# Final RMSNorm tail of the second sequence: transposes, squares, scaling and stores rearranged to overlap the last gate steps

A Trainium2 kernel in raw Bass, reviewed for correctness before it was run.

## The reference

~~~python
import jax, jax.numpy as jnp
from jax import lax
import numpy as np
D_MODEL = 1024
BATCH = 1
SEQ = 512
DEPTH = 1
DEC_BATCH = 1
DEC_SEQ = 512
PAST_LEN = 128
MIX_WIDTH = D_MODEL
MLA_WIDTH = MIX_WIDTH // 2
POOL_WIDTH = MIX_WIDTH - MLA_WIDTH
N_HEADS = 8
QK_NOPE_DIM = 64
QK_ROPE_DIM = 32
QK_HEAD_DIM = QK_NOPE_DIM + QK_ROPE_DIM
V_HEAD_DIM = MLA_WIDTH // N_HEADS
Q_LORA_RANK = D_MODEL // 4
KV_LORA_RANK = D_MODEL // 8
ROPE_THETA = 10000.0
Q_BLOCK = 128
POOL_WINDOWS = (2, 4, 8, 16)
N_POOL_GROUPS = len(POOL_WINDOWS)
POOL_GROUP_DIM = POOL_WIDTH // N_POOL_GROUPS
IN_WIDTH = Q_LORA_RANK + KV_LORA_RANK + QK_ROPE_DIM + POOL_WIDTH
D_FF = 2816
CONV_WIDTH = 3
PLE_DIM = 256
EPS = 1e-6
kernel_name = 'hybrid_mla_pool_encoder'
def _rmsnorm(x, g):
    xf = x.astype(jnp.float32)
    y = xf * lax.rsqrt(jnp.mean(xf * xf, axis=-1, keepdims=True) + EPS)
    return (y * g.astype(jnp.float32)).astype(x.dtype)
def _rope_tables(seq_len, dim, dtype):
    inv = 1.0 / (ROPE_THETA ** (np.arange(0, dim, 2, dtype=np.float32) / dim))
    ang = np.arange(seq_len, dtype=np.float32)[:, None] * inv[None, :]
    emb = np.concatenate([ang, ang], axis=-1)
    return jnp.asarray(np.cos(emb), dtype), jnp.asarray(np.sin(emb), dtype)
def _rope(x, cos, sin):
    half = x.shape[-1] // 2
    rot = jnp.concatenate([-x[..., half:], x[..., :half]], axis=-1)
    return x * cos + rot * sin
def _attend(q_nope, q_rope, k_nope, k_rope, v):
    B, S, H, dn = q_nope.shape
    nb = S // Q_BLOCK
    scale = QK_HEAD_DIM ** -0.5
    def block(args):
        qn, qr = args
        s = jnp.einsum('bqhd,bkhd->bhqk', qn, k_nope) + jnp.einsum('bqhd,bkd->bhqk', qr, k_rope)
        pr = jax.nn.softmax(s.astype(jnp.float32) * scale, axis=-1).astype(v.dtype)
        return jnp.einsum('bhqk,bkhd->bqhd', pr, v)
    qn_b = q_nope.reshape(B, nb, Q_BLOCK, H, dn).transpose(1, 0, 2, 3, 4)
    qr_b = q_rope.reshape(B, nb, Q_BLOCK, H, QK_ROPE_DIM).transpose(1, 0, 2, 3, 4)
    out = lax.map(block, (qn_b, qr_b))
    return out.transpose(1, 0, 2, 3, 4).reshape(B, S, H * V_HEAD_DIM)
def _multiscale_pool(u, pool_w, pool_scale):
    B, S, C = u.shape
    uf = u.astype(jnp.float32)
    cs = jnp.concatenate([jnp.zeros((B, 1, C), jnp.float32), jnp.cumsum(uf, axis=1)], axis=1)
    t = np.arange(S)
    means = []
    for g, w in enumerate(POOL_WINDOWS):
        lo = np.clip(t - w // 2, 0, S)
        hi = np.clip(t - w // 2 + w, 0, S)
        c = cs[:, :, g * POOL_GROUP_DIM:(g + 1) * POOL_GROUP_DIM]
        cnt = jnp.asarray((hi - lo).astype(np.float32))[None, :, None]
        means.append((c[:, hi] - c[:, lo]) / cnt)
    pooled = jnp.stack(means, axis=2)
    diff = (pooled - uf.reshape(B, S, N_POOL_GROUPS, POOL_GROUP_DIM)).astype(u.dtype)
    mixed = jnp.einsum('bsgc,gcd->bsgd', diff, pool_w).reshape(B, S, C)
    return mixed * pool_scale
def _dwconv3(h, conv_w, conv_b):
    hp = jnp.pad(h, ((0, 0), (1, 1), (0, 0)))
    return hp[:, :-2] * conv_w[0] + h * conv_w[1] + hp[:, 2:] * conv_w[2] + conv_b
def _layer(x, p, norm1, w_in, q_a_norm, w_q_b, kv_a_norm, w_kv_b, pool_w, pool_scale, w_out,
           norm2, w_up, conv_w, conv_b, w_down, norm3, w_ple_gate, b_ple_gate, w_ple_proj):
    B, S, _ = x.shape
    h = _rmsnorm(x, norm1) @ w_in
    o1 = Q_LORA_RANK
    o2 = o1 + KV_LORA_RANK
    o3 = o2 + QK_ROPE_DIM
    c_q, c_kv, k_rope, u = h[..., :o1], h[..., o1:o2], h[..., o2:o3], h[..., o3:]
    q = jnp.einsum('bsr,rhd->bshd', _rmsnorm(c_q, q_a_norm), w_q_b)
    kv = jnp.einsum('bsr,rhd->bshd', _rmsnorm(c_kv, kv_a_norm), w_kv_b)
    q_nope, q_rope = q[..., :QK_NOPE_DIM], q[..., QK_NOPE_DIM:]
    k_nope, v = kv[..., :QK_NOPE_DIM], kv[..., QK_NOPE_DIM:]
    cos, sin = _rope_tables(S, QK_ROPE_DIM, x.dtype)
    q_rope = _rope(q_rope, cos[:, None, :], sin[:, None, :])
    k_rope = _rope(k_rope, cos, sin)
    attn = _attend(q_nope, q_rope, k_nope, k_rope, v)
    pool = _multiscale_pool(u, pool_w, pool_scale)
    x = x + jnp.concatenate([attn, pool], axis=-1) @ w_out
    up = _dwconv3(_rmsnorm(x, norm2) @ w_up, conv_w, conv_b)
    gate, val = up[..., :D_FF], up[..., D_FF:]
    x = x + (jax.nn.silu(gate) * val) @ w_down
    g = jax.nn.sigmoid(_rmsnorm(x, norm3) @ w_ple_gate + b_ple_gate)
    x = x + (p @ w_ple_proj) * g
    return x
def _trunk(x, p, norm1, w_in, q_a_norm, w_q_b, kv_a_norm, w_kv_b, pool_w, pool_scale, w_out,
           norm2, w_up, conv_w, conv_b, w_down, norm3, w_ple_gate, b_ple_gate, w_ple_proj, final_norm):
    for i in range(DEPTH):
        x = _layer(x, p[i], norm1[i], w_in[i], q_a_norm[i], w_q_b[i], kv_a_norm[i], w_kv_b[i],
                   pool_w[i], pool_scale[i], w_out[i], norm2[i], w_up[i], conv_w[i], conv_b[i],
                   w_down[i], norm3[i], w_ple_gate[i], b_ple_gate[i], w_ple_proj[i])
    return _rmsnorm(x, final_norm)
def setup_inputs(seed: int = 0) -> dict:
    key = jax.random.key(seed)
    ks = jax.random.split(key, 24)
    f32 = jnp.float32
    def nrm(k, shape, fan_in):
        return jax.random.normal(k, shape, f32) * (fan_in ** -0.5)
    def gain(k, shape):
        return 1.0 + 0.05 * jax.random.normal(k, shape, f32)
    L = DEPTH
    return {
        'x_prompt': jax.random.normal(ks[0], (BATCH, SEQ, D_MODEL), f32),
        'x_sample': jax.random.normal(ks[1], (DEC_BATCH, DEC_SEQ, D_MODEL), f32),
        'p_prompt': jax.random.normal(ks[2], (DEPTH, BATCH, SEQ, PLE_DIM), f32),
        'p_sample': jax.random.normal(ks[3], (DEPTH, DEC_BATCH, DEC_SEQ, PLE_DIM), f32),
        'norm1': gain(ks[4], (L, D_MODEL)),
        'w_in': nrm(ks[5], (L, D_MODEL, IN_WIDTH), D_MODEL),
        'q_a_norm': gain(ks[6], (L, Q_LORA_RANK)),
        'w_q_b': nrm(ks[7], (L, Q_LORA_RANK, N_HEADS, QK_HEAD_DIM), Q_LORA_RANK),
        'kv_a_norm': gain(ks[8], (L, KV_LORA_RANK)),
        'w_kv_b': nrm(ks[9], (L, KV_LORA_RANK, N_HEADS, QK_NOPE_DIM + V_HEAD_DIM), KV_LORA_RANK),
        'pool_w': nrm(ks[10], (L, N_POOL_GROUPS, POOL_GROUP_DIM, POOL_GROUP_DIM), POOL_GROUP_DIM),
        'pool_scale': gain(ks[11], (L, POOL_WIDTH)),
        'w_out': nrm(ks[12], (L, MIX_WIDTH, D_MODEL), MIX_WIDTH),
        'norm2': gain(ks[13], (L, D_MODEL)),
        'w_up': nrm(ks[14], (L, D_MODEL, 2 * D_FF), D_MODEL),
        'conv_w': nrm(ks[15], (L, CONV_WIDTH, 2 * D_FF), CONV_WIDTH),
        'conv_b': 0.02 * jax.random.normal(ks[16], (L, 2 * D_FF), f32),
        'w_down': nrm(ks[17], (L, D_FF, D_MODEL), D_FF),
        'norm3': gain(ks[18], (L, D_MODEL)),
        'w_ple_gate': nrm(ks[19], (L, D_MODEL, D_MODEL), D_MODEL),
        'b_ple_gate': 0.02 * jax.random.normal(ks[20], (L, D_MODEL), f32),
        'w_ple_proj': nrm(ks[21], (L, PLE_DIM, D_MODEL), PLE_DIM),
        'final_norm': gain(ks[22], (D_MODEL,)),
    }
def reference(x_prompt, x_sample, p_prompt, p_sample, norm1, w_in, q_a_norm, w_q_b, kv_a_norm, w_kv_b,
              pool_w, pool_scale, w_out, norm2, w_up, conv_w, conv_b, w_down, norm3, w_ple_gate,
              b_ple_gate, w_ple_proj, final_norm):
    y_prompt = _trunk(x_prompt, p_prompt, norm1, w_in, q_a_norm, w_q_b, kv_a_norm, w_kv_b, pool_w,
                      pool_scale, w_out, norm2, w_up, conv_w, conv_b, w_down, norm3, w_ple_gate,
                      b_ple_gate, w_ple_proj, final_norm)
    y_sample = _trunk(x_sample, p_sample, norm1, w_in, q_a_norm, w_q_b, kv_a_norm, w_kv_b, pool_w,
                      pool_scale, w_out, norm2, w_up, conv_w, conv_b, w_down, norm3, w_ple_gate,
                      b_ple_gate, w_ple_proj, final_norm)
    return (y_prompt, y_sample)
_drawn_inputs = setup_inputs
def setup_inputs(seed=0):
    import zlib
    import numpy as np
    out = dict(_drawn_inputs(seed))
    spreads = {}
    factors = {'q_a_norm': 8.0,
     'kv_a_norm': 8.0,
     'conv_b': 18.047,
     'norm3': 200.0,
     'b_ple_gate': 200.0,
     'pool_scale': 8.0,
     'norm2': 6.879,
     'p_prompt': 2.794,
     'p_sample': 2.796,
     'w_ple_gate': 3.976,
     'w_ple_proj': 2.785}
    for name, (base, spread) in spreads.items():
        noise = np.random.default_rng([zlib.crc32(name.encode()), seed]).standard_normal(out[name].shape)
        drawn = base * np.exp(spread * noise) if base else spread * noise
        out[name] = __import__('jax').numpy.asarray(drawn.astype(out[name].dtype))
    for name, factor in factors.items():
        out[name] = (out[name] * factor).astype(out[name].dtype)
    return out
~~~

## The kernel before

This version passed the check below.

Parts that the change does not touch are left out, as marked.

~~~python
from contextlib import ExitStack
import numpy as np
import concourse.bass as bass
from concourse import mybir
F32 = mybir.dt.float32
F32R = mybir.dt.float32r
ACT = mybir.ActivationFunctionType
ALU = mybir.AluOpType
AX_X = mybir.AxisListType.X
P = 128
D = 1024
S = 512
NSEQ = 2
KT = D // P
TT = S // P
Q_RANK, KV_RANK, ROPE, NOPE, V_DIM, HEADS = 256, 128, 32, 64, 64, 8
HEAD = NOPE + ROPE
POOL_WINDOWS = (2, 4, 8, 16)
PAD = 8
UB = S + 2 * PAD
FF = 2816
FT = FF // P
NPAIR = FT // 2
EPS = 1e-6
LINE = 16
N1 = 4 * 2 * FT
N2, N3, GQ = N1 + KT, N1 + 2 * KT, N1 + 3 * KT
GKV, PSC, BG = GQ + 2, GQ + 3, GQ + 7
NPAR = BG + KT
T_IN, T_POOL, T_ATT, T_OUT = 0, 6, 9, 17
POOL_TILE = {3: 2, 2: 3, 1: 4, 0: 7}
MIX_BANK = (6, 7, 4, 5, 6, 7, 6, 7)
T_UP = T_OUT + NSEQ * KT
T_DN = T_UP
NU = 7 * NPAIR
T_GATE = T_DN + NU
DN_G = (0, None, 2, None, None, 1, None)
DN_S = (None, 1, None, 2, 0, None, 3)
DN_W = ((0, 0), None, (1, 0), None, None, None, (1, 1))
DN_T = (None, 3, None, 1, 0, 2, None)
DN_FRESH = (0, 1, 4)
DN_ADD = ((1, 4), (1, 0), (0, 4), (0, 4), (0, 0), (1, 4))
# ... lines 43 to 46 left out
ACT_TURNED = (1, 3, 5, 7, 9)
ACT_SQUARES = 5
BANK = {"1": 0, "2": 0, "6": 1, "7": 1, "4": 1, "5": 2, "3": 2}
FRESH = ("1", "6", "5")
STEADY = ("1", "6", "5", "2", "7", "3", "4")
UP_SLOT = {"1": 0, "6": 1, "5": 2, "2": 3, "7": 0, "3": 1, "4": 2}
UP_COUNT = {"2": 1, "1": 2, "6": 3, "5": 4, "7": 5, "3": 6, "4": 7}
ENTRY = ("1", "5", "6", "2", "7", "3", "4")
PIECE = {"1": 0, "2": 4, "b": 8, "3": 12, "5": 16, "6": 20, "7": 24, "4": 28}
WHOLE_DONE = (1, 2, 4, 8)
def encoder(nc, x, p_in, w, y, consts):
    with ExitStack() as ctx:
        def sb(name, shape, dt=F32):
            return ctx.enter_context(nc.sbuf_tensor(name, shape, dt))
        def sem(name):
            return ctx.enter_context(nc.semaphore(name))
        par = sb("par", [P, LINE * -(-NPAR // LINE)])
        XT = sb("XT", [P, NSEQ * KT * S])
        XH = sb("XH", [P, NSEQ, KT, S], F32R)
        XL = sb("XL", [P, NSEQ, KT, S], F32R)
        XS = (1, 0)
        xt = XT[:, :].rearrange("p (s k t) -> p s k t", s=NSEQ, k=KT)
        R = sb("R", [P, NSEQ, S])
        ident = sb("ident", [P, P])
        ones = sb("ones", [P, P])
        WR = sb("WR", [P, 2, KT, P])
        WH = sb("WH", [P, 2, KT, P], F32R)
        WL = sb("WL", [P, 2, KT, P], F32R)
        diag = sb("diag", [P, TT, P])
        edge = sb("edge", [P, 4, 2 * PAD])
        V_COL, R_COL, SSX, NB, FS, FV, FR, HALF, CP = 0, 40, 80, 88, 100, 116, 124, 132, 140
        RS, RC = FS, FV
        col = sb("col", [P, LINE * -(-(CP + 32) // LINE)])
        SF = sb("SF", [P, LINE * -(-5124 // LINE)])
        with ExitStack() as tail:
            TL = tail.enter_context(nc.sbuf_tensor("TL", [P, 14 * D], F32))
        GHL = sb("GHL", [P, 2, 2, NSEQ, S], F32R)
        WDHL = sb("WDHL", [P, 2, 2, D], F32R)
        CHL = sb("CHL", [P, 2, 3, NSEQ, S], F32R)
        RB = sb("RB", [P, S])
        xtok = [v.rearrange("p (a d) -> p a d", a=TT) for v in (SF[:, 0:TT * D], TL[:, 0:TT * D])]
        prow = XT[:, 4096 - 512:4096].rearrange("p (a d) -> p a d", a=4)
        SQ = SF[:, 0:1024].rearrange("p (s t) -> p s t", s=NSEQ)
        SQT = SF[:, 1024:1536]
# ... lines 91 to 94 left out
        PD = XT[:, 0:4096].rearrange("p (s g t) -> p s g t", s=NSEQ, g=4)
        cs = XT[:, 4096:7168].rearrange("p (c s t) -> p c s t", c=3, s=NSEQ)
        PT = XT[:, :].rearrange("p (a k q) -> p a k q", a=4, k=TT)
        PB = [SF[:, 0:512], SF[:, 512:1024], SF[:, 4608:5120]]
        VB = [v.rearrange("p (k d) -> p k d", d=P) for v in (SF[:, 3072:4096], SF[:, 1536:2560])]
        QF = R
        QTMP = SQT
        DR = [SF[:, 2560:3072], diag[:, :, :].rearrange("p t q -> p (t q)")]
        QH, QL = GHL[:, 0], GHL[:, 1]
        KH = WDHL[:, 0].rearrange("p s (h t) -> p s h t", h=2)
        KL = WDHL[:, 1].rearrange("p s (h t) -> p s h t", h=2)
        AR = TL[:, 12 * D:14 * D].rearrange("p (a t) -> p a t", a=4)
        M1C = TL[:, 4 * D:6 * D].rearrange("p (a t) -> p a t", a=4)
        SB = XT[:, 0:4 * S].rearrange("p (a t) -> p a t", a=4)
        TB = XT[:, 4 * S:8 * S].rearrange("p (a t) -> p a t", a=4)
        SG = SF[:, 0:2048].rearrange("p (f s t) -> p f s t", f=2, s=NSEQ)
        CV = SF[:, 2048:3072].rearrange("p (s t) -> p s t", s=NSEQ)
        M5C = SF[:, 3072:4096].rearrange("p (f t) -> p f t", f=2)
        E1 = SF[:, 4096:5120].rearrange("p (f t) -> p f t", f=2)
        RAW = [WR, TL[:, 12 * D:14 * D].rearrange("p (a k m) -> p a k m", a=2, k=KT)]
# ... lines 115 to 133 left out
        flat_w = WDHL[:, :, :, :].rearrange("p a c t -> p a (c t)").rearrange("p a (k t) -> p a k t", k=4)
        MOVE = {"1": (XH[:, 0, 0:4], XL[:, 0, 0:4]), "2": (XH[:, 0, 4:8], XL[:, 0, 4:8]),
                "5": (XH[:, 1, 0:4], XL[:, 1, 0:4]), "3": (XH[:, 1, 4:8], XL[:, 1, 4:8]),
                "b": (flat_c[:, 0], flat_c[:, 1]),
                "6": (flat_g[:, 0], flat_g[:, 1]), "7": (flat_w[:, 0], flat_w[:, 1]), "4": (flat_c[:, 0], flat_c[:, 1])}
        RAWE = TL[:, 0:2 * D].rearrange("p (a k m) -> p a k m", a=2, k=KT)
        EWH, EWL = (WDHL[:, a].rearrange("p v (k m) -> p v k m", k=KT) for a in range(2))
        PTS = TL[:, 10 * D:12 * D].rearrange("p (a t) -> p a t", a=4)
        PTR = SF[:, 2048:4096].rearrange("p (a t) -> p a t", a=4)
        GH, GL = flat_g[:, 0], flat_g[:, 1]
        sq3 = [SF[:, 2052:2564], SF[:, 2564:3076]]
        ptok = TL[:, 8 * D:10 * D].rearrange("p (s t d) -> p s t d", s=NSEQ, t=TT)
        PLR = SF[:, 3076:3588].rearrange("p (a k m) -> p a k m", a=2, k=2)
        GZ = SF[:, 3588:4612].rearrange("p (a t) -> p a t", a=2)
        GS = [SF[:, 4612:5124], SF[:, 1540:2052]]
        PLH = WDHL[:, 0].rearrange("p k (a m) -> p a k m", m=P)
        PLL = WDHL[:, 1].rearrange("p k (a m) -> p a k m", m=P)
        PH, PL = (CHL[:, :, :, :, :].rearrange("p a c s t -> p (a c s t)")[:, b * D:(b + 2) * D].rearrange("p (k s t) -> p k s t", k=2, s=NSEQ)
                  for b in (0, 2))
        gain_row = TL[:, 0:D]
        OT = TL[:, D:4 * D].rearrange("p (a d) -> p a d", a=3)
        ps = [ctx.enter_context(nc.psum_tensor(f"ps{b}", [P, 512], F32)) for b in range(8)]
        xt_dram = nc.dram_tensor("xt_scratch", (P, NSEQ * KT * S), F32, kind="Internal").ap()
        pt_dram = nc.dram_tensor("pt_scratch", (P, 4 * S), F32, kind="Internal").ap()
        g_dram = nc.dram_tensor("g_scratch", (P, 3 * NPAIR * S), F32, kind="Internal").ap().rearrange("p (j c) -> p j c", j=3)
        s_dram = nc.dram_tensor("s_scratch", (P, NPAIR * 4 * S), F32, kind="Internal").ap()
        t_dram = nc.dram_tensor("t_scratch", (P, NPAIR * 4 * S), F32, kind="Internal").ap()
        ident_in, norm1_in, gains_in, taps_in, tabs_in, edge_in, row_in = (sem(n) for n in (
            "ident_in", "norm1_in", "gains_in", "taps_in", "tabs_in", "edge_in", "row_in"))
        lane_in = [sem(f"lane_in{i}") for i in range(2 * TT)]
        x_in, wd_in, g_in = lane_in, lane_in[:4], lane_in[4:]
        win_in = [sem(f"win_in{i}") for i in range(2)]
        ring_in = [sem(f"ring_in{i}") for i in range(2)]
        poolw_in, wq_in, wkv_in = sem("poolw_in"), sem("wq_in"), sem("wkv_in")
        ple_in = [sem(f"ple_in{i}") for i in range(2)]
        p_in_sem = sem("p_tokens_in")
        g_out = [sem(f"g_out{i}") for i in range(2)]
        s_sum, s_out, t_in, t_sum, t_out = (sem(n) for n in ("s_sum", "s_out", "t_in", "t_sum", "t_out"))
        xt_spilled = [sem(f"xt_spilled{i}") for i in range(2)]
        xt_back = [sem(f"xt_back{i}") for i in range(4)]
        out_done = [sem(f"out_done{i}") for i in range(3)]
        w_hi, w_lo, rot_done = sem("w_hi"), sem("w_lo"), sem("rot_done")
        consts_set, par_tr, par_copied = sem("consts_set"), sem("par_tr"), sem("par_copied")
# ... lines 177 to 201 left out
        tap1, tap0, conv_done, silu_done, g_ready = (sem(n) for n in (
            "tap1", "tap0", "conv_done", "silu_done", "g_ready"))
        cp_ready = sem("cp_ready")
        g_hi, g_lo, dn_tile, dn_ready, dn_free = (sem(n) for n in ("g_hi", "g_lo", "dn_tile", "dn_ready", "dn_free"))
        x3_sq, p_tr_ready, p_hi, p_lo = (sem(n) for n in ("x3_sq", "p_tr_ready", "p_hi", "p_lo"))
        pl_hi, pl_lo = sem("pl_hi"), sem("pl_lo")
        gate_ready, ple_ready, gz_ready, sig_ready, gp_ready, x4_ready = (sem(n) for n in (
            "gate_ready", "ple_ready", "gz_ready", "sig_ready", "gp_ready", "x4_ready"))
        f_tr, f_sq, f_sum, f_v, f_r, f_out = (sem(n) for n in ("f_tr", "f_sq", "f_sum", "f_v", "f_r", "f_out"))
        block = ctx.enter_context(nc.Block())
        def slot(n):
            return (n if n < T_GATE else n + 1) % 2
        def d_slot(n):
            return (n + 3) % 4
        def unit_done(n):
            p, k = divmod(n, NPAIR)
            return (dn_ready, 4 * p + 4) if k == NPAIR - 1 else (dn_tile, n - p + 1)
        def x_bank(u):
            return ps[(4, 5, 6, 2, 3)[u % 5]]
        def f_bank(g):
            return ps[[2, 3, 6, 7, 2, 3, 6, 7, 2, 3, 6, 7, 0, 1, 4, 5][g]]
        def mm3(pe, out, wh, wl, xh, xl, first, last, skip=False):
            pe.matmul(out, wh, xh, start=first, stop=False, skip_group_check=skip)
            pe.matmul(out, wh, xl, start=False, stop=False, skip_group_check=skip)
            return pe.matmul(out, wl, xh, start=False, stop=last, skip_group_check=skip)
        def p_buf(v):
            return PB[v % 3]
        def s_bank(v):
            return ps[(2, 3, 1)[v % 3]]
        def kv_place(i):
            return (slot(T_ATT), 5) if i == 0 else (slot(T_ATT + 1), 0)
        def split_kv_hi(act, i, free, count):
            a, b = kv_place(i)
            act.wait_ge(free, count)
            act.activation(WH[:, a, b:b + 2, :].rearrange("p c (h d) -> p h c d", h=2),
                           WR[:, a, b:b + 2, :].rearrange("p h (c d) -> p h c d", c=2), ACT.Copy).then_inc(w_hi, 1)
        def split_kv_lo(dve, i, count):
            a, b = kv_place(i)
            dve.wait_ge(w_hi, count + 1)
            for c in range(2):
                hi, lo = (v[:, a, b + c, :].rearrange("p (h d) -> p h d", h=2) for v in (WH, WL))
                ins = dve.tensor_tensor(lo, WR[:, a, b:b + 2, c * NOPE:(c + 1) * NOPE], hi.bitcast(F32), ALU.subtract)
            ins.then_inc(w_lo, 1)
        def split_w_hi(act, n, free, count, cols=KT, base=0):
            if free is not None:
                act.wait_ge(free, count)
            act.activation(WH[:, slot(n), base:cols, :], WR[:, slot(n), base:cols, :], ACT.Copy).then_inc(w_hi, 1)
        def split_w_lo(dve, n, count, cols=KT, base=0):
            dve.wait_ge(w_hi, count + 1)
            dve.tensor_tensor(WL[:, slot(n), base:cols, :], WR[:, slot(n), base:cols, :],
                              WH[:, slot(n), base:cols, :].bitcast(F32), ALU.subtract).then_inc(w_lo, 1)
        def diff_pair(q):
            g, s = 3 - q // 2, q % 2
# ... lines 255 to 298 left out
        def _(sp):
            sp.dma_start(ident[:, :], consts["ident"]).then_inc(ident_in, 16)
            cols_in = [320, 256, 416 + 3 * P, 416 + 2 * P, 416 + P, 0, None, 128, 416]
            def load_x(s, q):
                cols = slice(q * 2 * P, (q + 1) * 2 * P)
                sp.dma_start(xtok[s][:, :, cols], x[s].rearrange("(t p) d -> p t d", p=P)[:, :, cols]).then_inc(x_in[s * TT + q], 16)
            def first_in(n):
                sp.dma_start(WR[:, n, :, :], wtile(w["w_in"][:, cols_in[n]:cols_in[n] + P])).then_inc(win_in[n], 16)
# ... lines 307 to 477 left out
            for n in range(4, NU):
# ... lines 479 to 499 left out
                if n == 8:
                    sp.wait_ge(conv_done, 4 * FT)
                    sp.wait_ge(pt_out, 16)
                    sp.dma_start(SF[:, 2048:4096], pt_dram).then_inc(p_in_sem, 16)
            def store(s):
                for t in range(TT):
                    g = s * TT + t
                    sp.wait_ge(f_out, 2 * (g + 1))
                    sp.dma_start(y[s][t * P:(t + 1) * P, :], OT[:, g % 3, :]).then_inc(out_done[g % 3], 16)
            def gate_load(k):
                m, n = k % KT, T_GATE + k
                sp.wait_ge(w_lo, n - 1 if k else n - 2)
                sp.dma_start(WR[:, slot(n), :, :], wtile(w["w_ple_gate"][:, m * P:(m + 1) * P])).then_inc(ring_in[slot(n)], 16)
            def ple_load(k):
                m = k % KT
                if k >= 2:
                    sp.wait_ge(pl_lo, k - 1)
                else:
                    sp.wait_ge(p_lo, 4)
                sp.dma_start(PLR[:, k % 2], wtile(w["w_ple_proj"][:, m * P:(m + 1) * P])).then_inc(ple_in[k % 2], 16)
            for k in range(NSEQ * KT):
                gate_load(k)
                ple_load(k)
                if k == KT:
                    sp.wait_ge(dn_ready, 28)
                    sp.dma_start(gain_row, w["final_norm"].partition_broadcast(P)).then_inc(row_in, 16)
                if k == NSEQ * KT - 3:
                    store(0)
            store(1)
            for a in range(3):
                sp.wait_ge(out_done[a], 16 * ((NSEQ * TT + 2 - a) // 3))
        @block.tensor
        def _(pe):
            def x_unit(u):
                s, f = divmod(u, KT)
                pe.wait_ge(x_in[s * TT + f // 2], 16)
                if u >= 5:
                    pe.wait_ge(x_split, u - 4)
                b = x_bank(u)
                for t in range(TT):
                    ins = pe.transpose(b[:, t * P:(t + 1) * P], xtok[s][:, t, f * P:(f + 1) * P], ident[:, :])
                ins.then_inc(x_tr, 1)
            def in_tile(a, s, kts=range(KT), fresh=False):
                n = a + (a >= T_POOL)
                for k in kts:
                    if fresh:
                        pe.wait_ge(x_split, s * KT + k + 1)
                    ins = mm3(pe, ps[2 * (a % 2) + s][:, :], WH[:, slot(n), k, :], WL[:, slot(n), k, :],
                              XH[:, s, k, :], XL[:, s, k, :], k == 0, k == KT - 1)
                    if k == KT - 1:
                        ins.then_inc(acc_ready, 1)
            def mix(q):
# ... lines 552 to 573 left out
            pe.wait_ge(norm1_in, 16)
            pe.transpose(ps[7][:, 0:KT], prow[0:KT, 3, :], ident[0:KT, 0:KT]).then_inc(par_tr, 1)
            def unread(count):
                for _ in range(count):
# ... lines 578 to 588 left out
            rest = NPAR - N2
            pe.transpose(ps[7][:, 256:256 + rest], prow[0:rest, 2, :], ident[0:rest, 0:rest]).then_inc(par_tr, 1)
            pe.wait_ge(w_lo, 1)
            for k in range(KT):
# ... lines 593 to 912 left out
            for n in range(NU - 3, NU):
                down(n)
            def gate(k):
                s, m = divmod(k, KT)
                n, c = T_GATE + k, k % 2
                pe.wait_ge(w_lo, n + 1)
                if k >= 2:
                    pe.wait_ge(gz_ready, k - 1)
                else:
                    pe.wait_ge(dn_free, 16 + c + 1)
# ... lines 923 to 929 left out
                if k >= 2:
                    pe.wait_ge(gp_ready, k - 1)
                else:
                    pe.wait_ge(dn_free, 20 + c + 1)
# ... lines 934 to 936 left out
                ins.then_inc(ple_ready, 1)
            def turn_x4(s, tiles=range(TT)):
                for t in tiles:
                    for h in range(2):
                        g = (s * TT + t) * 2 + h
                        if 4 <= g < 12:
                            pe.wait_ge(f_out, g - 3)
                        for f in range(4):
                            ins = pe.transpose(f_bank(g)[:, f * P:(f + 1) * P],
                                               xt[:, XS[s], 4 * h + f, t * P:(t + 1) * P], ident[:, :])
                        ins.then_inc(f_tr, 1)
            pe.wait_ge(p_lo, 4)
            gate(0)
            spread(B_X3, 7)
            for k in range(1, KT):
                gate(k)
            pe.wait_ge(v_ready, 7)
            pe.wait_ge(sq_sum, 15 + 2 * KT)
            pe.wait_ge(dn_free, 24)
            sums(2, 1).then_inc(ss_ready, 1)
            gate(KT)
            pe.wait_ge(r_copied, 3)
            spread(B_X3 + 1, 3)
            gate(KT + 1)
            pe.wait_ge(r_copied, 4)
            pe.wait_ge(x4_ready, KT)
            turn_x4(0, [0, 1])
            gate(KT + 2)
            gate(KT + 3)
            turn_x4(0, [2, 3])
            for k in range(KT + 4, 2 * KT):
                gate(k)
            pe.wait_ge(x4_ready, 2 * KT)
            turn_x4(1)
        @block.scalar
        def _(act):
            act.dma_start(prow[0:KT, 3, :], w["norm1"].rearrange("(k p) -> k p", p=P)).then_inc(norm1_in, 16)
            small = [("norm2", 8), ("norm3", 8), ("q_a_norm", 2), ("kv_a_norm", 1), ("pool_scale", 4),
                     ("b_ple_gate", 8)]
            r = 0
            for name, k in small:
                act.dma_start(prow[r:r + k, 2, :], w[name].rearrange("(k p) -> k p", p=P)).then_inc(gains_in, 16)
                r += k
            taps = [w["conv_w"][k] for k in range(3)] + [w["conv_b"]]
            for k in range(4):
                h = (k % 2) * 44
                act.dma_start(prow[h:h + 44, k // 2, :], taps[k].rearrange("(k p) -> k p", p=P)).then_inc(taps_in, 16)
            def x_unit(u):
                s, f = divmod(u, KT)
                act.wait_ge(x_tr, u + 1)
                if u in ACT_TURNED:
                    act.activation(xt[:, XS[s], f, :], x_bank(u)[:, :], ACT.Copy)
                act.activation(XH[:, s, f, :], x_bank(u)[:, :], ACT.Copy, scale=par[:, N1 + f:N1 + f + 1]).then_inc(x_hi, 1)
            def squares(rows):
                for row in rows:
                    s, t = divmod(row, TT)
# ... lines 993 to 995 left out
                    act.activation(SF[:, 4096:5120], xtok[s][:, t, :], ACT.Square,
                                   accum_out=col[:, SSX + s * TT + t:SSX + s * TT + t + 1]).then_inc(x_sq, 1)
            act.wait_ge(consts_set, 1)
            act.activation(SF[:, 4096:4097], ones[:, 0:1], ACT.Copy)
# ... lines 1000 to 1010 left out
            def copy_r(q, bank):
                act.wait_ge(rb_ready, q + 1)
                act.activation(R[:, q % 2, :], ps[bank][:, :], ACT.Copy).then_inc(r_copied, 1)
            def c_split(c, s):
                act.activation(CHL[:, 0, c, s, :], cs[:, c, s, :], ACT.Copy).then_inc(c_hi, 1)
            def diff_hi(q):
                g, s = 3 - q // 2, q % 2
                act.wait_ge(diff_ready[s], 4 - g)
                if q == 6:
                    act.wait_ge(acc_ready, 16)
                act.activation(diff_pair(q)[0], PD[:, s, g, :], ACT.Copy).then_inc(d_hi, 1)
            def mix_out(q):
                g, s = 3 - q // 2, q % 2
                act.wait_ge(mix_ready, q + 1)
                act.activation(PD[:, s, g, :] if g else XH[:, s, 4, :], ps[MIX_BANK[q]][:, :], ACT.Copy,
                               scale=par[:, PSC + g:PSC + g + 1]).then_inc(mix_hi, 1)
            def keep(q):
                g, s = 3 - q // 2, q % 2
                act.wait_ge(mix_hi, q + 1)
                act.activation(XH[:, s, 4 + g, :], PD[:, s, g, :], ACT.Copy).then_inc(keep_hi, 1)
            def load_hi(n, free, count):
                act.wait_ge(win_in[slot(n)], 16 * (n // 2 + 1 - (n > T_POOL and n % 2 == 0)))
# ... lines 1033 to 1036 left out
            for s in range(NSEQ):
                act.wait_ge(kr_ready, s + 1)
                for h in range(2):
                    act.activation(KH[NOPE:HEAD, s, h, :], SQ[NOPE:HEAD, s, :], ACT.Copy).then_inc(kr_hi, 1)
            load_hi(3, acc_ready, 4)
            load_hi(4, acc_ready, 6)
# ... lines 1043 to 1375 left out
            def m1_copy(m):
                act.wait_ge(dn_ready, m + 1)
                act.activation(M1C[:, m, :], ps[m][:, :], ACT.Copy).then_inc(m_copied, 1)
            def x3_hi_of(j):
                s, m = X3[j]
                act.wait_ge(dn_free, X3_ADDED[j])
                act.activation(XH[:, s, m, :], xt[:, XS[s], m, :], ACT.Copy,
                               scale=par[:, N3 + m:N3 + m + 1]).then_inc(b_hi, 1)
                if j >= 2:
                    act.wait_ge(sq_sum, 15 + j - 1)
                else:
                    act.wait_ge(p_lo, 4)
                act.activation(sq3[j % 2], xt[:, XS[s], m, :], ACT.Square).then_inc(x3_sq, 1)
            def p_high(s):
                act.wait_ge(p_in_sem, 48)
                for k in range(2):
                    act.activation(PH[:, k, s, :], PTR[:, 2 * s + k, :], ACT.Copy).then_inc(p_hi, 1)
            def gate_hi(k, free, count):
                n = T_GATE + k
# ... lines 1395 to 1413 left out
            def ple_hi(k, free, count):
                act.wait_ge(ple_in[k % 2], 16 * (k // 2 + 1))
                act.wait_ge(free, count)
                act.activation(PLH[:, k % 2], PLR[:, k % 2], ACT.Copy).then_inc(pl_hi, 1)
            def gate(k):
                m = k % KT
                if k + 2 < 2 * KT:
                    gate_hi(k + 2, gate_ready, k + 1)
                act.wait_ge(gz_ready, k + 1)
                if k >= 2:
                    act.wait_ge(x4_ready, k - 1)
                act.activation(GS[k % 2], GZ[:, k % 2, :], ACT.Sigmoid, bias=par[:, BG + m:BG + m + 1]).then_inc(sig_ready, 1)
                if k + 2 < 2 * KT:
                    ple_hi(k + 2, ple_ready, k + 1)
            def finish(tiles):
                for t in tiles:
                    for h in range(2):
                        g = 2 * t + h
                        act.wait_ge(f_tr, g + 1)
                        if g >= 2:
                            act.wait_ge(f_sq, g - 1)
                        act.activation(SQ[:, h, :], f_bank(g)[:, :], ACT.Square,
                                       accum_out=col[:, FS + g:FS + g + 1]).then_inc(f_sq, 1)
            for k in range(2):
                ple_hi(k, m_summed, 6 * NPAIR + 4)
            copy_r(B_X3, 7)
            for k in range(KT):
                if k < 4:
                    x3_hi_of(12 + k)
                gate(k)
            copy_r(B_X3 + 1, 3)
            gate(KT)
            gate(KT + 1)
            finish([0, 1])
            gate(KT + 2)
            gate(KT + 3)
            finish([2, 3])
            for k in range(KT + 4, 2 * KT):
                gate(k)
            finish(range(TT, 2 * TT))
        @block.vector
        def _(dve):
            def f32(v):
                return v.bitcast(F32)
            dve.memset(ones[:, :], 1.0).then_inc(consts_set, 1)
            dve.memset(col[:, HALF:HALF + 8], -0.5).then_inc(consts_set, 1)
            dve.wait_ge(par_tr, 1)
            dve.tensor_copy(par[:, N1:N2], ps[7][:, 0:KT]).then_inc(par_copied, 1)
            dve.wait_ge(par_copied, 1)
            def x_turned(u):
                s, f = divmod(u, KT)
                dve.wait_ge(x_hi, u + 1)
                dve.tensor_copy(xt[:, XS[s], f, :], x_bank(u)[:, :])
            def x_low(u):
                s, f = divmod(u, KT)
                dve.wait_ge(x_hi, u + 1)
                dve.scalar_tensor_tensor(XL[:, s, f, :], x_bank(u)[:, :], par[:, N1 + f:N1 + f + 1],
                                         f32(XH[:, s, f, :]), ALU.mult, ALU.subtract).then_inc(x_split, 1)
            for u in range(3):
                if u not in ACT_TURNED:
                    x_turned(u)
# ... lines 1475 to 1487 left out
            split_w_lo(dve, 1, 1)
            def mean(out, total, n, done=None):
                dve.tensor_scalar(out, total, 1.0 / n, EPS, ALU.mult, ALU.add).then_inc(done, 1)
            def diagonal(q, cols):
                dve.wait_ge(col_ready, cols)
                if q:
                    dve.wait_ge(rb_ready, q)
# ... lines 1495 to 1497 left out
            for row in range(ACT_SQUARES, NSEQ * TT):
# ... lines 1499 to 1502 left out
                dve.tensor_tensor_reduce(R[:, :, :].rearrange("p s t -> p (s t)"), xtok[s][:, t, :], xtok[s][:, t, :], 1.0, 0.0,
                                         ALU.mult, ALU.add, col[:, SSX + row:SSX + row + 1]).then_inc(x_split, 1)
            dve.wait_ge(x_split, NSEQ * KT + NSEQ * TT - ACT_SQUARES)
            dve.wait_ge(x_sq, ACT_SQUARES)
# ... lines 1507 to 1515 left out
            def times_r(n, s, out):
                dve.wait_ge(r_copied, s + 1)
                dve.wait_ge(acc_ready, 2 * n + s + 1)
                return dve.tensor_tensor(out, ps[2 * (n % 2) + s][:, :], R[:, s, :], ALU.mult).then_inc(acc_free, 1)
            def mix_low(q):
                s = q % 2
                dve.wait_ge(mix_hi, q + 1)
                dve.scalar_tensor_tensor(XL[:, s, 4, :], ps[MIX_BANK[q]][:, :], par[:, PSC:PSC + 1],
                                         f32(XH[:, s, 4, :]), ALU.mult, ALU.subtract).then_inc(mix_lo, 1)
            def latent(a, c, s):
                times_r(a, s, cs[:, c, s, :])
# ... lines 1527 to 1531 left out
            def apply(c, s, gain, bank):
                dve.scalar_tensor_tensor(cs[:, c, s, :], cs[:, c, s, :], par[:, gain:gain + 1], ps[bank][:, :],
                                         ALU.mult, ALU.mult).then_inc(c_applied, 1)
            def latent_low(c, s, count):
                dve.wait_ge(c_hi, count)
                dve.tensor_tensor(CHL[:, 1, c, s, :], cs[:, c, s, :], f32(CHL[:, 0, c, s, :]), ALU.subtract).then_inc(c_lo, 1)
            chained = 0
            for n in range(1):
                if n == 0:
                    for s in range(NSEQ):
# ... lines 1542 to 1544 left out
                        if s:
                            dve.wait_ge(kr_ready, s)
                        dve.tensor_tensor(SQT[NOPE:HEAD, :], kr[HEAD:P, :], tab_k[HEAD:P, :], ALU.mult).then_inc(kr_step, 1)
                        dve.tensor_tensor(SQ[NOPE:HEAD, s, :], kr[NOPE:HEAD, :], tab_k[NOPE:HEAD, :], ALU.mult).then_inc(kr_step, 1)
                        dve.wait_ge(kr_step, 2 * s + 2)
# ... lines 1550 to 1959 left out
            def add_down(j):
# ... lines 1961 to 1970 left out
                dve.tensor_tensor(xt[:, XS[s], base + m, :], xt[:, XS[s], base + m, :], ps[4 * (1 - g % 2) + m][:, :],
                                  ALU.add).then_inc(dn_free, 1)
            def x3_low(j):
                s, m = X3[j]
                dve.wait_ge(b_hi, 32 + j + 1)
                dve.scalar_tensor_tensor(XL[:, s, m, :], xt[:, XS[s], m, :], par[:, N3 + m:N3 + m + 1], f32(XH[:, s, m, :]),
                                         ALU.mult, ALU.subtract).then_inc(b_lo, 1)
            def p_low(s):
                for k in range(2):
# ... lines 1980 to 2000 left out
            def ple_low(k):
                dve.wait_ge(pl_hi, k + 1)
                dve.tensor_tensor(PLL[:, k % 2], PLR[:, k % 2], f32(PLH[:, k % 2]), ALU.subtract).then_inc(pl_lo, 1)
            def gate(k):
                s, m = divmod(k, KT)
                c = k % 2
                dve.wait_ge(gate_ready, k + 1)
                if k >= 2:
                    dve.wait_ge(sig_ready, k - 1)
                dve.tensor_tensor(GZ[:, c, :], ps[4 + c][:, :], R[:, s, :], ALU.mult).then_inc(gz_ready, 1)
                if k + 2 < 2 * KT:
                    split_w_lo(dve, T_GATE + k + 2, T_GATE + k + 2)
                dve.wait_ge(ple_ready, k + 1)
                dve.wait_ge(sig_ready, k + 1)
                dve.tensor_tensor(GS[c], ps[c][:, :], GS[c], ALU.mult).then_inc(gp_ready, 1)
                dve.wait_ge(gp_ready, k + 1)
                dve.tensor_tensor(xt[:, XS[s], m, :], xt[:, XS[s], m, :], GS[c], ALU.add).then_inc(x4_ready, 1)
                if k + 2 < 2 * KT:
                    ple_low(k + 2)
            def finish(tiles):
                def stats(t):
                    dve.wait_ge(f_sq, 2 * t + 2)
                    dve.tensor_tensor(col[:, FV + t:FV + t + 1], col[:, FS + 2 * t:FS + 2 * t + 1],
                                      col[:, FS + 2 * t + 1:FS + 2 * t + 2], ALU.add).then_inc(f_sum, 1)
                    dve.wait_ge(f_sum, t + 1)
                    mean(col[:, FV + t:FV + t + 1], col[:, FV + t:FV + t + 1], D, f_v)
                stats(tiles[0])
                for t in tiles:
                    if t + 1 in tiles:
                        stats(t + 1)
                    dve.wait_ge(f_r, t + 1)
                    if t >= 3:
                        dve.wait_ge(out_done[t % 3], 16 * (t // 3))
                    for h in range(2):
                        cols = slice(h * S, (h + 1) * S)
                        dve.scalar_tensor_tensor(OT[:, t % 3, cols], f_bank(2 * t + h)[:, :],
                                                 col[:, FR + t:FR + t + 1], gain_row[:, cols], ALU.mult, ALU.mult).then_inc(f_out, 1)
            def norm3(s):
                dve.wait_ge(ss_ready, 6 + s)
                mean(col[:, V_COL + 32 + 4 * s:V_COL + 36 + 4 * s], ps[2 if s else 6][:, 4 * s:4 * s + 4], D, v_ready)
                diagonal(B_X3 + s, 7 + s)
            norm3(0)
            for k in range(2):
                ple_low(k)
            split_w_lo(dve, T_GATE + 1, T_GATE + 1)
            for m in range(4):
                add_down(20 + m)
            dve.wait_ge(r_copied, 3)
            for k in range(KT):
                if k < 4:
                    x3_low(12 + k)
                gate(k)
            norm3(1)
            dve.wait_ge(r_copied, 4)
            gate(KT)
            gate(KT + 1)
            dve.wait_ge(row_in, 16)
            finish([0, 1])
            gate(KT + 2)
            gate(KT + 3)
            finish([2, 3])
            for k in range(KT + 4, 2 * KT):
                gate(k)
            finish(range(TT, 2 * TT))
        @block.gpsimd
        def _(pool):
            def rot_columns(n, k):
                q = ROPE // 2
                pool.tensor_scalar(WR[:, slot(n), 0:k, HEAD:HEAD + q], WR[:, slot(n), 0:k, HEAD - q:HEAD], -1.0, 1.0,
                                   ALU.mult, ALU.mult).then_inc(rot_done, 1)
                pool.tensor_copy(WR[:, slot(n), 0:k, HEAD + q:P], WR[:, slot(n), 0:k, NOPE:NOPE + q]).then_inc(rot_done, 1)
            def root(q, n, count):
                pool.wait_ge(v_ready, count)
                pool.tensor_tensor(col[:, R_COL + 4 * q:R_COL + 4 * q + n], col[:, V_COL + 4 * q:V_COL + 4 * q + n],
                                   col[:, HALF:HALF + n], ALU.pow).then_inc(col_ready, 1)
            pool.wait_ge(win_in[0], 16)
            rot_columns(T_IN, KT)
            pool.wait_ge(consts_set, 2)
            root(B_X, 8, 1)
            pool.wait_ge(kr_done, 4)
            for s in range(NSEQ):
                pool.wait_ge(acc_free, 2 + s + 1)
                pool.tensor_tensor(SQ[:, s, :], cs[:, 2, s, :], cs[:, 2, s, :], ALU.mult).then_inc(sq_ready, 1)
            def diff_low(q):
                g, s = 3 - q // 2, q % 2
# ... lines 2086 to 2092 left out
            def add_turned(n):
                pool.wait_ge(q_step, n + 1)
                pool.wait_ge(qf_ready, n + 1)
                pool.tensor_tensor(QF[NOPE:HEAD, n % 2, :], QF[NOPE:HEAD, n % 2, :], QTMP[NOPE:HEAD, :],
                                   ALU.add).then_inc(q_rot, 1)
            root(B_KV, 8, 2)
            pool.wait_ge(xt_spilled[0], 16)
# ... lines 2100 to 2106 left out
            for s in range(NSEQ):
                pool.wait_ge(acc_free, 10 + s + 1)
                pool.tensor_tensor(SQ[:, s, :], cs[:, 0, s, :], cs[:, 0, s, :], ALU.mult).then_inc(sq_part, 1)
            pool.wait_ge(wq_in, 32)
            rot_columns(T_ATT, 4)
            for s in range(NSEQ):
                pool.wait_ge(acc_free, 12 + s + 1)
                if s:
                    pool.wait_ge(sq_ready, 3)
                pool.tensor_tensor(SQT, cs[:, 1, s, :], cs[:, 1, s, :], ALU.mult).then_inc(sq_part, 1)
                pool.wait_ge(sq_part, s + 3)
                pool.tensor_tensor(SQ[:, s, :], SQ[:, s, :], SQT, ALU.add).then_inc(sq_ready, 1)
            root(B_Q, 4, 3)
            root(B_Q + 1, 4, 4)
# ... lines 2121 to 2286 left out
_WEIGHTS = ["norm1", "w_in", "q_a_norm", "w_q_b", "kv_a_norm", "w_kv_b", "pool_w", "pool_scale", "w_out", "norm2",
# ... lines 2288 to 2300 left out
def kernel(**inputs):
# ... lines 2302 to 2305 left out
    def dram(name, a):
        a = np.ascontiguousarray(a)
        arrays[f"in_{name}"] = a
        return nc.dram_tensor(f"in_{name}", a.shape, mybir.dt.from_np(a.dtype), kind="ExternalInput").ap()
# ... lines 2310 to 2313 left out
    y = [nc.dram_tensor(f"out_{i}", (S, D), F32, kind="ExternalOutput").ap() for i in range(NSEQ)]
# ... lines 2315 to 2318 left out
~~~

## The change

The final norm of the second sequence used to begin only after all sixteen gate steps. The rewrite transposes, squares and pre-scales the first half of the features (tiles 0 to 3) before the last gate step. It handles tiles 4 to 6 as soon as step 14 is added, so only tile 7's transpose and a 128-column square remain at the end. ScalarE and VectorE then each scale one half of a row block into a fresh buffer, `OTE`, and the last block is stored in two pieces.

~~~diff
--- before.py
+++ after.py
@@ -151,8 +151,10 @@
         PH, PL = (CHL[:, :, :, :, :].rearrange("p a c s t -> p (a c s t)")[:, b * D:(b + 2) * D].rearrange("p (k s t) -> p k s t", k=2, s=NSEQ)
                   for b in (0, 2))
         gain_row = TL[:, 0:D]
         OT = TL[:, D:4 * D].rearrange("p (a d) -> p a d", a=3)
+        OTE = TL[:, 4 * D:8 * D].rearrange("p (a d) -> p a d", a=4)
+        GX = TL[:, 8 * D:10 * D].rearrange("p (a t) -> p a t", a=4)
         ps = [ctx.enter_context(nc.psum_tensor(f"ps{b}", [P, 512], F32)) for b in range(8)]
         xt_dram = nc.dram_tensor("xt_scratch", (P, NSEQ * KT * S), F32, kind="Internal").ap()
         pt_dram = nc.dram_tensor("pt_scratch", (P, 4 * S), F32, kind="Internal").ap()
         g_dram = nc.dram_tensor("g_scratch", (P, 3 * NPAIR * S), F32, kind="Internal").ap().rearrange("p (j c) -> p j c", j=3)
@@ -219,8 +221,10 @@
         def x_bank(u):
             return ps[(4, 5, 6, 2, 3)[u % 5]]
         def f_bank(g):
             return ps[[2, 3, 6, 7, 2, 3, 6, 7, 2, 3, 6, 7, 0, 1, 4, 5][g]]
+        def late_bank(t, h):
+            return ps[((2, 3, 6, 7), (4, 0, 5, 1))[h][t]]
         def mm3(pe, out, wh, wl, xh, xl, first, last, skip=False):
             pe.matmul(out, wh, xh, start=first, stop=False, skip_group_check=skip)
             pe.matmul(out, wh, xl, start=False, stop=False, skip_group_check=skip)
             return pe.matmul(out, wl, xh, start=False, stop=last, skip_group_check=skip)
@@ -524,11 +528,19 @@
                     sp.wait_ge(dn_ready, 28)
                     sp.dma_start(gain_row, w["final_norm"].partition_broadcast(P)).then_inc(row_in, 16)
                 if k == NSEQ * KT - 3:
                     store(0)
-            store(1)
+            for t in range(TT):
+                g = TT + t
+                rows = slice(t * P, (t + 1) * P)
+                sp.wait_ge(sig_ready, NSEQ * KT + t + 1)
+                if t == TT - 1:
+                    sp.dma_start(y[1][rows, 0:S], OTE[:, t, 0:S]).then_inc(out_done[g % 3], 16)
+                sp.wait_ge(f_out, 2 * TT + t + 1)
+                first = S if t == TT - 1 else 0
+                sp.dma_start(y[1][rows, first:D], OTE[:, t, first:D]).then_inc(out_done[g % 3], 16)
             for a in range(3):
-                sp.wait_ge(out_done[a], 16 * ((NSEQ * TT + 2 - a) // 3))
+                sp.wait_ge(out_done[a], 16 * (3, 4, 2)[a])
         @block.tensor
         def _(pe):
             def x_unit(u):
                 s, f = divmod(u, KT)
@@ -963,12 +975,31 @@
             turn_x4(0, [0, 1])
             gate(KT + 2)
             gate(KT + 3)
             turn_x4(0, [2, 3])
-            for k in range(KT + 4, 2 * KT):
+            def turn_late(t, h, fs):
+                for f in fs:
+                    ins = pe.transpose(late_bank(t, h)[:, f * P:(f + 1) * P],
+                                       xt[:, XS[1], 4 * h + f, t * P:(t + 1) * P], ident[:, :])
+                ins.then_inc(f_tr, 1)
+            for k in range(KT + 4, 2 * KT - 1):
                 gate(k)
+            pe.wait_ge(x4_ready, KT + 4)
+            pe.wait_ge(f_out, 2 * TT)
+            for t in range(TT):
+                turn_late(t, 0, range(4))
+            gate(2 * KT - 1)
+            pe.wait_ge(x4_ready, 2 * KT - 1)
+            for t in range(TT):
+                if t == 2:
+                    pe.wait_ge(gz_ready, 2 * KT)
+                if t == 3:
+                    pe.wait_ge(gp_ready, 2 * KT)
+                turn_late(t, 1, range(3))
             pe.wait_ge(x4_ready, 2 * KT)
-            turn_x4(1)
+            for t in range(TT):
+                pe.wait_ge(f_sq, 4 * TT + t + 1)
+                turn_late(t, 1, range(3, 4))
         @block.scalar
         def _(act):
             act.dma_start(prow[0:KT, 3, :], w["norm1"].rearrange("(k p) -> k p", p=P)).then_inc(norm1_in, 16)
             small = [("norm2", 8), ("norm3", 8), ("q_a_norm", 2), ("kv_a_norm", 1), ("pool_scale", 4),
@@ -1447,11 +1478,25 @@
             finish([0, 1])
             gate(KT + 2)
             gate(KT + 3)
             finish([2, 3])
-            for k in range(KT + 4, 2 * KT):
+            for k in range(KT + 4, 2 * KT - 1):
                 gate(k)
-            finish(range(TT, 2 * TT))
+            def late_square(n, t, h, cols, out):
+                act.wait_ge(f_tr, n + 1)
+                act.wait_ge(f_sq, n - 1)
+                act.activation(SQ[:, n % 2, cols], late_bank(t, h)[:, cols], ACT.Square, accum_out=col[:, out:out + 1]).then_inc(f_sq, 1)
+            for t in range(TT):
+                late_square(2 * TT + t, t, 0, slice(0, S), FS + 2 * TT + 2 * t)
+            gate(2 * KT - 1)
+            for t in range(TT):
+                late_square(3 * TT + t, t, 1, slice(0, 3 * P), FS + 2 * TT + 2 * t + 1)
+            for t in range(TT):
+                late_square(4 * TT + t, t, 1, slice(3 * P, S), SSX + t)
+            for t in range(TT):
+                act.wait_ge(f_r, TT + t + 1)
+                act.wait_ge(f_sum, 2 * TT + t + 1)
+                act.activation(OTE[:, t, 0:S], GX[:, t, :], ACT.Copy, scale=col[:, FR + TT + t:FR + TT + t + 1]).then_inc(sig_ready, 1)
         @block.vector
         def _(dve):
             def f32(v):
                 return v.bitcast(F32)
@@ -2058,11 +2103,33 @@
             finish([0, 1])
             gate(KT + 2)
             gate(KT + 3)
             finish([2, 3])
-            for k in range(KT + 4, 2 * KT):
+            for k in range(KT + 4, 2 * KT - 1):
                 gate(k)
-            finish(range(TT, 2 * TT))
+            for t in range(TT):
+                dve.wait_ge(f_sq, 2 * TT + t + 1)
+                dve.tensor_tensor(GX[:, t, :], late_bank(t, 0)[:, :], gain_row[:, 0:S], ALU.mult)
+            gate(2 * KT - 1)
+            for t in range(TT):
+                c = FV + TT + t
+                dve.wait_ge(f_sq, 3 * TT + t + 1)
+                dve.tensor_tensor(col[:, c:c + 1], col[:, FS + 2 * (TT + t):FS + 2 * (TT + t) + 1],
+                                  col[:, FS + 2 * (TT + t) + 1:FS + 2 * (TT + t) + 2], ALU.add).then_inc(f_sum, 1)
+            def late_stats(t):
+                c = FV + TT + t
+                dve.wait_ge(f_sum, TT + t + 1)
+                dve.wait_ge(f_sq, 4 * TT + t + 1)
+                dve.tensor_tensor(col[:, c:c + 1], col[:, c:c + 1], col[:, SSX + t:SSX + t + 1], ALU.add).then_inc(f_sum, 1)
+                dve.wait_ge(f_sum, 2 * TT + t + 1)
+                mean(col[:, c:c + 1], col[:, c:c + 1], D, f_v)
+            late_stats(0)
+            for t in range(TT):
+                if t + 1 < TT:
+                    late_stats(t + 1)
+                dve.wait_ge(f_r, TT + t + 1)
+                dve.scalar_tensor_tensor(OTE[:, t, S:D], late_bank(t, 1)[:, :], col[:, FR + TT + t:FR + TT + t + 1],
+                                         gain_row[:, S:D], ALU.mult, ALU.mult).then_inc(f_out, 1)
         @block.gpsimd
         def _(pool):
             def rot_columns(n, k):
                 q = ROPE // 2
~~~

## The check

The check is the build for the chip, then a run in the instruction-level simulator with its race detector on. The run must end, and the outputs must be finite and agree with the reference within bounds. The ways it can end:

A. it passes
B. a data race: two accesses to the same memory (SBUF, PSUM or DRAM) that nothing orders, a PSUM bank conflict among them
C. a semaphore race: a wait that different increments can meet, or an increment or clear that is not ordered with a wait and can change what the wait sees
D. deadlock or hang: instructions wait on each other for ever, whether the build finds the cycle, the simulator stops, or the run times out
E. NaN or inf turns up in an output or on the way
F. wrong values: finite, but they differ from the reference by more than the check allows
G. a read of memory that was never written or still holds another tile's data, or an access out of bounds
H. the build refuses the kernel: no space, an operand or instruction that the hardware rules do not allow, or a check of the builder such as low-precision accumulation
I. the chip stops the program with an error

## The review, before the run

Counts on entry to the new tail: the first sequence's eight half blocks leave `f_tr` = 8, `f_sq` = 8, `f_out` = 8, `f_sum` = 4. The existing `finish` uses `f_tr, g + 1` and `f_sq, g - 1`, so both semaphores start from zero.

**Least trusted: the third transpose round against the third square round.**

`turn_late` increments `f_tr` once per call.
- Round one (h=0, four calls) takes it to 12.
- Round two (h=1, `range(3)`) takes it to 16.
- Round three (tile 7) would make 17 to 20.

On ScalarE, `late_square` increments `f_sq` once per call.
- n = 8..11 takes it to 12.
- n = 12..15 takes it to 16.
- n = 16..19 would make 17 to 20. Each of these first runs `act.wait_ge(f_tr, n + 1)`, so the first needs `f_tr` at 17.

Before its third round TensorE runs `pe.wait_ge(f_sq, 4 * TT + t + 1)`, which is 17 at t = 0. At that point `f_sq` can be at most 16. The 17th increment belongs to the square of columns 384:512, which waits for the very transpose TensorE is holding back.

So TensorE waits for `f_sq` 17 and ScalarE waits for `f_tr` 17. No other engine in the shown code increments either one, and the base-zero counts leave no room for a hidden increment.

The purpose of the wait is to keep TensorE out of a bank whose columns 0:384 ScalarE is still squaring. That read is n = 12 + t, so the count needed is `3 * TT + t + 1`, 13 to 16. VectorE uses that number for the partial sum and correctly uses `4 * TT + t + 1` in `late_stats`.

The others stall behind the pair. VectorE stops in `late_stats(0)` at `f_sq` 17, GpSimd gets no further `f_v`, and SP waits for `sig_ready` 17.

**Could something fail earlier?**

- Round one: `x4_ready` 12 covers second-sequence tiles 0 to 3. `f_out` 8 covers the last reads of banks 2, 3, 6, 7. Safe.
- Gate 15 uses banks 5 and 1, apart from round one's banks. ScalarE and VectorE both finish their first-half work before gate 15, in the same order as TensorE. No cycle there.
- Round two: `x4_ready` 15 covers tiles 4 to 6 and means banks 4 and 0 were read by gate 14. Bank 5 waits for `gz_ready` 16 and bank 1 for `gp_ready` 16. Safe.
- `GX` lies on the old `ptok` area, used long before. VectorE reads each bank after ScalarE's square through `f_sq` 9 + t, so there is no collision. `gain_row` is covered by the earlier `row_in` wait.
- `OTE` lies on TL 4D:8D, partly the old `M1C`, and is distinct from `OT`, `gain_row` and `GX`. It is written only after the blocked point.
- `SQ` reuse: `f_sq, n - 1` covers the square two back. Safe.
- Columns: FS+8..15 and FV/FR+4..7 are in range. SSX 80..83 is reused long after its first reader.
- `f_sum`: 4, then 5..8, then 9..12, matching `TT + t + 1` and `2 * TT + t + 1`.
- `out_done` totals: lane 0 has blocks 0, 3, 6; lane 1 has 1, 4 and two pieces of 7; lane 2 has 2 and 5. This is (3, 4, 2) as written.
- `sig_ready` is 16 after the gates, then 17..20, matching SP's wait.
- Numerics: a sum of squares in three pieces is equivalent, and the transposes are fp32.
- Shapes: all slices are within one bank and the operands match.

Nothing found earlier would stop the run before it reaches the circular wait.

Chances: A 2%, B 2%, C 1%, D 93%, E 0%, F 1%, G 0%, H 1%, I 0%.

Forecast: D.

## The result

The version failed with a data race.

~~~text
RaceCondition: Single-core race (core 0)
READ(CHL) without proper synchronization with prior op WRITE(TL) which is DVE instruction #1153, but this READ is only synchronized with DVE instructions through #1148.
Prior Instruction I-9032 : DVE TensorTensor wait:S[f_sq]>=10 out=[dt.float32@TL_set+8704:[[14336, 128], [1, 512]]] in=[dt.float32@ps3_set:[[512, 128], [1, 512]], dt.float32@TL_set:[[14336, 128], [1, 512]]] op=AluOpType.mult 
Current Instruction I-5155 :  PE Matmult wait:S[gp_ready]>=14 out=[dt.float32@ps1_set:[[512, 128], [1, 512]]] in=[dt.float32r@CHL_set+512:[[6144, 128], [1, 512]], dt.float32r@WDHL_set+128:[[4096, 128], [1, 128]]] start_tensor_calc=True stop_tensor_calc=False tile_size=(128, 128) tile_position=(0, 0) 
~~~

## The repair

A later version passed the same check. Against the failing version:

~~~diff
--- before.py
+++ after.py
@@ -146,20 +146,20 @@
         PLR = SF[:, 3076:3588].rearrange("p (a k m) -> p a k m", a=2, k=2)
         GZ = SF[:, 3588:4612].rearrange("p (a t) -> p a t", a=2)
         GS = [SF[:, 4612:5124], SF[:, 1540:2052]]
         PLH = WDHL[:, 0].rearrange("p k (a m) -> p a k m", m=P)
         PLL = WDHL[:, 1].rearrange("p k (a m) -> p a k m", m=P)
         PH, PL = (CHL[:, :, :, :, :].rearrange("p a c s t -> p (a c s t)")[:, b * D:(b + 2) * D].rearrange("p (k s t) -> p k s t", k=2, s=NSEQ)
                   for b in (0, 2))
         gain_row = TL[:, 0:D]
         OT = TL[:, D:4 * D].rearrange("p (a d) -> p a d", a=3)
-        OTE = TL[:, 4 * D:8 * D].rearrange("p (a d) -> p a d", a=4)
-        GX = TL[:, 8 * D:10 * D].rearrange("p (a t) -> p a t", a=4)
+        OTE = XT[:, 4096:8192].rearrange("p (a d) -> p a d", a=4)
+        GX = TL[:, 12 * D:14 * D].rearrange("p (a t) -> p a t", a=4)
         ps = [ctx.enter_context(nc.psum_tensor(f"ps{b}", [P, 512], F32)) for b in range(8)]
         xt_dram = nc.dram_tensor("xt_scratch", (P, NSEQ * KT * S), F32, kind="Internal").ap()
         pt_dram = nc.dram_tensor("pt_scratch", (P, 4 * S), F32, kind="Internal").ap()
         g_dram = nc.dram_tensor("g_scratch", (P, 3 * NPAIR * S), F32, kind="Internal").ap().rearrange("p (j c) -> p j c", j=3)
         s_dram = nc.dram_tensor("s_scratch", (P, NPAIR * 4 * S), F32, kind="Internal").ap()
         t_dram = nc.dram_tensor("t_scratch", (P, NPAIR * 4 * S), F32, kind="Internal").ap()
         ident_in, norm1_in, gains_in, taps_in, tabs_in, edge_in, row_in = (sem(n) for n in (
             "ident_in", "norm1_in", "gains_in", "taps_in", "tabs_in", "edge_in", "row_in"))
         lane_in = [sem(f"lane_in{i}") for i in range(2 * TT)]
@@ -991,19 +991,19 @@
             pe.wait_ge(x4_ready, 2 * KT - 1)
             for t in range(TT):
                 if t == 2:
                     pe.wait_ge(gz_ready, 2 * KT)
                 if t == 3:
                     pe.wait_ge(gp_ready, 2 * KT)
                 turn_late(t, 1, range(3))
             pe.wait_ge(x4_ready, 2 * KT)
             for t in range(TT):
-                pe.wait_ge(f_sq, 4 * TT + t + 1)
+                pe.wait_ge(f_sq, 3 * TT + t + 1)
                 turn_late(t, 1, range(3, 4))
         @block.scalar
         def _(act):
             act.dma_start(prow[0:KT, 3, :], w["norm1"].rearrange("(k p) -> k p", p=P)).then_inc(norm1_in, 16)
             small = [("norm2", 8), ("norm3", 8), ("q_a_norm", 2), ("kv_a_norm", 1), ("pool_scale", 4),
                      ("b_ple_gate", 8)]
             r = 0
             for name, k in small:
                 act.dma_start(prow[r:r + k, 2, :], w[name].rearrange("(k p) -> k p", p=P)).then_inc(gains_in, 16)
@@ -1488,19 +1488,18 @@
             for t in range(TT):
                 late_square(2 * TT + t, t, 0, slice(0, S), FS + 2 * TT + 2 * t)
             gate(2 * KT - 1)
             for t in range(TT):
                 late_square(3 * TT + t, t, 1, slice(0, 3 * P), FS + 2 * TT + 2 * t + 1)
             for t in range(TT):
                 late_square(4 * TT + t, t, 1, slice(3 * P, S), SSX + t)
             for t in range(TT):
                 act.wait_ge(f_r, TT + t + 1)
-                act.wait_ge(f_sum, 2 * TT + t + 1)
                 act.activation(OTE[:, t, 0:S], GX[:, t, :], ACT.Copy, scale=col[:, FR + TT + t:FR + TT + t + 1]).then_inc(sig_ready, 1)
         @block.vector
         def _(dve):
             def f32(v):
                 return v.bitcast(F32)
             dve.memset(ones[:, :], 1.0).then_inc(consts_set, 1)
             dve.memset(col[:, HALF:HALF + 8], -0.5).then_inc(consts_set, 1)
             dve.wait_ge(par_tr, 1)
             dve.tensor_copy(par[:, N1:N2], ps[7][:, 0:KT]).then_inc(par_copied, 1)
~~~

## Which parts matter

Each of these was run through the same check:

- only the part of the repair at lines 155 to 156 (from `OTE = TL[:, 4 * D:8 * D].rearrange("p (a d) -> p a d", a=4)`) of the failing version: deadlocked ("DeadlockException: Deadlock detected! / simulate(): machine quiescent with 19 timeline(s) still parked — deadlock: /   core 0 I-5178: parked on DeviceAcquire { device: Engine { engine: PE, component: WAIT_STAGE }, role: OTHER, parts: DeviceParts { mask: 65535, mode: 0 } }")
- only the part of the repair at lines 1000 to 1000 (from `pe.wait_ge(f_sq, 4 * TT + t + 1)`) of the failing version: failed with a data race, as before
- only the part of the repair at lines 1497 to 1497 (from `act.wait_ge(f_sum, 2 * TT + t + 1)`) of the failing version: failed with a data race, as before
- the repair without its part at lines 155 to 156 (from `OTE = TL[:, 4 * D:8 * D].rearrange("p (a d) -> p a d", a=4)`) of the failing version: failed with a data race, as before
- the repair without its part at lines 1000 to 1000 (from `pe.wait_ge(f_sq, 4 * TT + t + 1)`) of the failing version: deadlocked ("DeadlockException: Deadlock detected! / simulate(): machine quiescent with 19 timeline(s) still parked — deadlock: /   core 0 I-5178: parked on DeviceAcquire { device: Engine { engine: PE, component: WAIT_STAGE }, role: OTHER, parts: DeviceParts { mask: 65535, mode: 0 } }")
- the repair without its part at lines 1497 to 1497 (from `act.wait_ge(f_sum, 2 * TT + t + 1)`) of the failing version: passed the check

## Why

**The fault: `GX` is placed on bytes that the last gate step still reads under another name.** `TL` is allocated inside `with ExitStack() as tail:`, and that block closes right after the allocation. The tensors allocated next are `GHL`, `WDHL` and `CHL`. Per partition they hold 2·2·2·512 = 4096, 2·2·1024 = 4096 and 2·3·2·512 = 6144 elements. The sum is 14336, exactly the 14·D of `TL`. So `GHL` covers `TL` 0:4D, `WDHL` covers 4D:8D and `CHL` covers 8D:14D. The message agrees: `CHL_set+512` and `TL_set+8704` collide, and 8192 + 512 = 8704.

`PH` with b = 0 is `CHL` 0:2048, which is `TL` 8D:10D. The change writes `GX = TL[:, 8 * D:10 * D]`, which is `PH` to the byte. `GX` t = 0 and 2 fall on `PH[:, 0, 0]` and `PH[:, 1, 0]`, the first sequence. `GX` t = 1 and 3 fall on `PH[:, 0, 1]` and `PH[:, 1, 1]`, the second sequence, which gates 8 to 15 use.

**The two instructions.** The VectorE write waits for `f_sq` 10, which is `2 * TT + t + 1` at t = 1. It reads `ps3`, which is `late_bank(1, 0)`, and writes 8192 + 512 = 8704. The TensorE read waits for `gp_ready` 14, which is `k - 1` at k = 15. It writes `ps1` and reads `PLH[:, 1]` (`WDHL` + 128) and `PH[:, 0, 1]` (`CHL` + 512). It is the first product of gate 15's projection.

**Why nothing orders them.** On VectorE the `GX` loop stands after gate 14 and before `gate(2 * KT - 1)`. Its only waits are for `f_sq` 9 to 12, which ScalarE raises before gate 15. TensorE's `gp_ready` 14 comes from VectorE's gate 13. The overwrite can land before, during or after the projection. If the tool numbers operations and not waits, gate 14's three operations are #1149 to #1151, `GX` t = 0 is #1152 and t = 1 is #1153. That fits "through #1148".

**A second fault stood behind the first.** On TensorE, `pe.wait_ge(f_sq, 4 * TT + t + 1)` stands before `turn_late(t, 1, range(3, 4))`. At t = 0 it needs `f_sq` 17, and that transpose would raise `f_tr` to 17. On ScalarE, `late_square` with n = 16 waits for `f_tr` 17 before it raises `f_sq` to 17. After the two earlier rounds both semaphores stand at 16, so each engine waits for the other. Gate 15 precedes this point in TensorE's code, so the race is reported first.

**The repair.**
- Lines 155 to 156 remove the race. `GX` at `TL` 12D:14D is `CHL` 4096:6144, outside `PH` and `PL` (`CHL` 0:4096). This is a cure and not a silenced check, because the two no longer share bytes. Alone it deadlocks; without it the repair still races.
- Line 1000 removes the deadlock. The count `3 * TT + t + 1` is that of the square of columns 0:384 in the same bank. Without it the repair deadlocks; alone it leaves the race.
- Line 1497 has nothing to do with either. The repair without it passed.

**Not settled.** `OTE` and `GX` moved in one part, so no run separates them. The old `OTE` lay on `WDHL`, which holds `PLH` and `PLL`. Its writes wait for `f_r`, which follows the last transposes and so gate 15. By the code they look ordered, and moving `GX` and line 1000 alone would probably be enough (not run).

## On a chip

Yes. The Trainium skill's page "Trainium Architecture — The Big Picture" says that engines run in parallel and that unsynchronised access to the same memory is a real hazard; by the code, gate 15 could then multiply gain-scaled features in place of `PH`, which spoils feature tile 7 of the second sequence and, through its norm, whole rows. Unrepaired, the circular wait at `f_sq` 17 and `f_tr` 17 would also stop a chip, which rests on the code alone.

## The review in hindsight

The circular wait that the review worked out is real: the run with only lines 155 to 156 repaired deadlocked. It was the second fault on the path, so D was the wrong letter.

The step that went wrong is "`GX` lies on the old `ptok` area, used long before." That treats `TL` as memory of its own and looks only for other views of `TL`. The same assumption stands in "`OTE` lies on TL 4D:8D, partly the old `M1C`".

The allocation lines show otherwise. `with ExitStack() as tail:` ends before `GHL`, `WDHL` and `CHL` are made, and their sizes add up to 14·D. `PH, PL` are defined just above the new views, from `CHL` at b = 0 and b = 2. With `CHL` starting at 8D, `PH` is 8D:10D, the very range given to `GX`. The placement of the `GX` loop before VectorE's `gate(2 * KT - 1)` then shows that the second sequence's half of `PH` is still needed.

The check "Could something fail earlier?" was the right question. It covered PSUM banks and semaphore counts, but not SBUF ranges shared under different tensor names.

## What to carry to other kernels

When a change places a new buffer on old memory, work out its byte range and list every tensor over that range, including tensors allocated after a scope has closed; views of the same name are not the whole list. For each overlap, find the last reader and writer on every engine and DMA queue and the waits that order the new write after them, above all when the change moves work ahead of a step that used to come first. A fault found late in the program does not settle how it fails: here a real deadlock stood behind a race that came earlier in TensorE's code.
